# A change to a kernel

A Trainium2 kernel in Tile. Each change is traced through the code before it is run; then its result is given, and at the end why.

## The inputs

From the reference program:

~~~python
D_MODEL = 1024
BATCH = 1
SEQ = 2048
DEPTH = 1
MIX_WIDTH = D_MODEL
SB_WIDTH = D_MODEL // 2
SB_HEADS = 8
SB_HEAD_DIM = SB_WIDTH // SB_HEADS
POOL_WIDTH = MIX_WIDTH - SB_WIDTH
POOL_WINDOWS = (2, 4, 8, 16)
POOL_GROUPS = len(POOL_WINDOWS)
POOL_GROUP_DIM = POOL_WIDTH // POOL_GROUPS
IN_WIDTH = 3 * SB_WIDTH + POOL_WIDTH
D_FF = -(-8 * D_MODEL // (3 * 256)) * 256
Q_BLOCK = 128
N_MOD = 6
EPS = 1e-6
kernel_name = "hybrid_stickbreak_pool_block"
_drawn_inputs = setup_inputs
def setup_inputs(seed: int = 0) -> dict:
    key = jax.random.key(seed)
    ks = jax.random.split(key, 16)
    f32 = jnp.float32
    def nrm(k, shape, fan_in):
        return jax.random.normal(k, shape, f32) * fan_in ** -0.5
    def gain(k):
        return 1.0 + 0.05 * jax.random.normal(k, (DEPTH, D_MODEL), f32)
    return {
        "x": jax.random.normal(ks[0], (BATCH, SEQ, D_MODEL), f32),
        "c": jax.random.normal(ks[1], (BATCH, D_MODEL), f32),
        "w_cond": nrm(ks[2], (DEPTH, D_MODEL, N_MOD * D_MODEL), D_MODEL),
        "b_cond": 0.01 * jax.random.normal(ks[3], (DEPTH, N_MOD * D_MODEL), f32),
        "g_mix_pre": gain(ks[4]),
        "g_mix_post": gain(ks[5]),
        "w_in": nrm(ks[6], (DEPTH, D_MODEL, IN_WIDTH), D_MODEL),
        "w_pool": nrm(ks[7], (DEPTH, POOL_GROUPS, POOL_GROUP_DIM, POOL_GROUP_DIM), POOL_GROUP_DIM),
        "pool_scale": 1.0 + 0.1 * jax.random.normal(ks[8], (DEPTH, POOL_WIDTH), f32),
        "w_out": nrm(ks[9], (DEPTH, MIX_WIDTH, D_MODEL), MIX_WIDTH),
        "g_ffn_pre": gain(ks[10]),
        "g_ffn_post": gain(ks[11]),
        "w_gate": nrm(ks[12], (DEPTH, D_MODEL, D_FF), D_MODEL),
        "w_up": nrm(ks[13], (DEPTH, D_MODEL, D_FF), D_MODEL),
        "w_down": nrm(ks[14], (DEPTH, D_FF, D_MODEL), D_FF),
    }
def setup_inputs(seed=0):
    import zlib
    import numpy as np
    out = dict(_drawn_inputs(seed))
    spreads = {}
    factors = {'b_cond': 3.724}
    for name, (base, spread) in spreads.items():
        noise = np.random.default_rng([zlib.crc32(name.encode()), seed]).standard_normal(out[name].shape)
        drawn = base * np.exp(spread * noise) if base else spread * noise
        out[name] = __import__('jax').numpy.asarray(drawn.astype(out[name].dtype))
    for name, factor in factors.items():
        out[name] = (out[name] * factor).astype(out[name].dtype)
    return out
~~~

## The kernel

This version passes the check below. Parts that the changes do not touch are left out, as marked.

~~~python
import itertools
from contextlib import ExitStack
import concourse.bass as bass
import concourse.tile as tile
from concourse import mybir
from concourse.masks import make_identity
from concourse._compat import with_exitstack
F32 = mybir.dt.float32
F32R = mybir.dt.float32r
AF = mybir.ActivationFunctionType
ALU = mybir.AluOpType
ET = mybir.EngineType
PSUM = bass.MemoryType.PSUM
DRAM = bass.MemoryType.DRAM
P = 128
S = 2048
D = 1024
KC = D // P
HK = KC // 2
HEADS = 8
DH = 64
SBW = 512
NG = 4
DFF = 2816
NF = DFF // P
TB = 512
NTB = S // TB
NT = S // P
EPS = 1e-6
NEG = -1e30
LAG = 2
OFF = 7
# ... lines 33 to 38 stand in the diff
@with_exitstack
def block_kernel(ctx, tc, x, c, w_cond, b_cond, g_mix_pre, g_mix_post, w_in, w_pool,
                 pool_scale, w_out, g_ffn_pre, g_ffn_post, w_gate, w_up, w_down, out):
    nc = tc.nc
    xf = x[0]
    of = out[0]
    w_cond, w_in, w_out = w_cond[0], w_in[0], w_out[0]
    w_gate, w_up, w_down = w_gate[0], w_up[0], w_down[0]
    w_pool = w_pool[0]
    def raw(ap):
        return ap.bitcast(F32)
    def split(hi, lo, src, low=nc.vector):
        nc.scalar.copy(hi, src)
        low.tensor_tensor(lo, src, raw(hi), ALU.subtract)
    def rows(w):
        return w.rearrange("(kc p) n -> p kc n", p=P)
    def mm3(ps, terms, first=True, last=True):
        n = len(terms)
        for i, ((lh, ll), (rh, rl)) in enumerate(terms):
            nc.tensor.matmul(ps, lh, rh, start=first and i == 0, stop=False)
            nc.tensor.matmul(ps, lh, rl, start=False, stop=False)
            nc.tensor.matmul(ps, ll, rh, start=False, stop=last and i == n - 1)
    def open_pool(stack, name, bufs=1, side=None):
# ... lines 62 to 72 left out
    x1d = [dt(f"x1d{i}", [P, D]) for i in range(NT)]
    h2d = [dt(f"h2d{i}", [P, KC, P]) for i in range(NT)]
    ga = [{n: dt(f"ga{sb}{n}", [P, NF // 2, TB]) for n in ("a11", "a12", "s1", "s2", "s3", "s4", "a22")} for sb in range(2)]
# ... lines 76 to 78 left out
    wod = [dt(f"wod{k}", [2, P, D]) for k in range(KC)]
    gmd = dt("gmd", [P, D])
    gfd = dt("gfd", [P, D])
# ... lines 82 to 85 left out
    mods = {n: const.tile([P, KC], F32, tag=n, name=n) for n in ("am", "bm", "af", "bf")}
# ... lines 87 to 89 left out
    def rstd_of(pool, ss, name):
        v = pool.tile([P, 1], F32, tag="rs_v", bufs=2, name=f"{name}_v")
        nc.vector.tensor_scalar(v, ss, 1.0 / D, EPS, ALU.mult, ALU.add)
# ... lines 93 to 95 left out
    def modulated_t(pool, new_ps, xs, a, b, name):
        for half in range(2):
# ... lines 98 to 101 left out
            h32 = ft("tr", f"{name}_h{half}", (P, 4, P)) if pool is fx else pool.tile([P, 4, P], F32, tag="h32", bufs=4, name=f"{name}_h{half}")
            for j in range(4):
                kc = 4 * half + j
                if half:
                    nc.scalar.activation(h32[:, j, :], pt[:, j * P:(j + 1) * P], AF.Identity,
                                         bias=b[:, kc:kc + 1], scale=a[:, kc:kc + 1])
                else:
                    nc.vector.tensor_scalar(h32[:, j, :], pt[:, j * P:(j + 1) * P],
                                            a[:, kc:kc + 1], b[:, kc:kc + 1], ALU.mult, ALU.add)
            yield slice(4 * half, 4 * half + 4), h32
# ... lines 112 to 118 left out
    def psum(tag, bufs, name):
        return psp.tile([P, TB], F32, tag=tag, bufs=bufs, name=name)
    turn = [0]
    def mm_ps(name, alone=False):
        turn[0] += 1
        return z_ps(name) if turn[0] % 2 and not alone else mm_only(name)
    def bank_cycle(*tags):
        tags = itertools.cycle(tags)
        return lambda name: psum(next(tags), 1, name)
    z_ps, t_ps, av_ps, mm_only = bank_cycle("z0", "z1", "z2"), bank_cycle("w0", "w1"), bank_cycle("a0", "a1"), bank_cycle("mm")
    ident_r = c1.tile([P, P], F32R, tag="ident_r", name="ident_r")
    nc.vector.tensor_copy(ident_r, ident)
    ones = c1.tile([P, P], F32, tag="ones", name="ones")
    nc.vector.memset(ones, 1.0)
    one = ones[:, 0:1]
    ones_r = c1.tile([P, P], F32R, tag="ones_r", name="ones_r")
    nc.vector.tensor_copy(ones_r, ones)
# ... lines 136 to 145 left out
    cs = c1.tile([P, KC], F32, tag="cs", name="cs")
# ... lines 147 to 155 left out
    cond = open_pool(condst, "cond", bufs=2, side="right")
    ht = {}
    lows = []
    c_sb = cond.tile([P, KC], F32, tag="c", bufs=1, name="c_sb")
    nc.sync.dma_start(c_sb, c[0].rearrange("(p kc) -> p kc", p=P))
    vrows = cond.tile([P, P], F32, tag="vrows", bufs=1, name="vrows")
# ... lines 162 to 165 left out
    nc.scalar.activation(cs, c_sb, AF.Sigmoid)
    nc.vector.tensor_tensor(cs, cs, c_sb, ALU.mult)
# ... lines 168 to 171 left out
    def cond_load(part, kc, wc):
        nc.sync.dma_start(wc, wc_rows[:, kc, part * D:(part + 1) * D])
        return wc
    def cond_step(acc, kc, wc):
        if kc == 0:
            nc.vector.tensor_scalar_mul(acc, wc, cs[:, 0:1])
        else:
            nc.vector.scalar_tensor_tensor(acc, wc, cs[:, kc:kc + 1], acc, ALU.mult, ALU.add)
    def new_wc(name):
        return cond.tile([P, D], F32, tag="wc", bufs=4, name=name)
    def new_acc(part):
        return cond.tile([P, D], F32, tag="acc", bufs=2, name=f"acc{part}")
    def column_part(acc, part, dst):
        ps = t_ps(f"cp{part}")
        for kc in range(KC):
            nc.tensor.matmul(ps[:, kc:kc + 1], acc[:, kc * P:(kc + 1) * P], ones[:, 0:1],
                             start=True, stop=True)
        nc.vector.tensor_tensor(dst, ps[:, 0:KC], colv[:, part * KC:(part + 1) * KC], ALU.add)
    def plus_one_times(dst, g0):
        nc.vector.scalar_tensor_tensor(dst, dst, 1.0, colv[:, g0:g0 + KC], ALU.add, ALU.mult)
    def gate_part(acc, part, g_post, dst):
        hi, lo = (tokp.tile([P, D], F32R, tag=tag, name=f"gs{part}{tag}") for tag in ("xt", "xs"))
        split(hi, lo, acc)
        g = spare[:, 2 + part // 5]
        nc.sync.dma_start(g, g_post.partition_broadcast(P))
        for _ in range(4):
            yield
        for half in range(2):
            cols = slice(half * TB, (half + 1) * TB)
            ps = z_ps(f"gp{part}_{half}")
            nc.tensor.matmul(ps, ones_r, hi[:, cols], start=True, stop=False)
            nc.tensor.matmul(ps, ones_r, lo[:, cols], start=False, stop=True)
# ... lines 204 to 215 stand in the diff
                nc.scalar.mul(wc, wc, cs[:, kc:kc + 1])
                other = wc if kc == 6 else other
                if kc == 7:
                    nc.gpsimd.tensor_tensor(wc, wc, other, ALU.add)
                    last_sum[part] = wc
            if kc == 0 and part in (2, 5):
                nc.vector.tensor_tensor(acc[0:1, :], acc[0:1, :], b, ALU.add)
            yield
    def cond_end(part, acc):
# ... lines 225 to 231 stand in the diff
        else:
            column_part(acc, part, mods["bf" if part == 3 else "af"])
            if part == 4:
                plus_one_times(mods["af"], 56)
    def rest_of_cond():
        end = iter(())
        for part in (2, 3, 4, 5):
            acc = new_acc(part)
            for _ in cond_sums(part, acc):
                next(end, None)
                yield
            for _ in end:
                pass
            end = cond_end(part, acc)
        for _ in end:
            yield
    def normed_rows(tb, j, xs=None):
        t0 = tb * TB + j * P
        xt = tokp.tile([P, D], F32, tag="xt", name=f"xt{tb}_{j}")
        ss = tokp.tile([P, 1], F32, tag="ss", name=f"ss{tb}_{j}")
        if xs is None:
            xs = tokp.tile([P, D], F32, tag="xs", name=f"xs{tb}_{j}")
# ... lines 254 to 259 left out
        if tb == 1:
            return lambda: nc.scalar.mul(xs, xt, r) if j % 2 else nc.vector.tensor_scalar_mul(xs, xt, r)
        nc.vector.tensor_scalar_mul(xs, xt, r)
        return xs
    def tokens(tb, k, cols=slice(0, TB)):
        if tb == 1:
            both = ht[1][k // HK]
            return both[:, 0, k % HK, cols], both[:, 1, k % HK, cols]
        return ht[tb][0][:, k, cols], ht[tb][1][:, k, cols]
    def new_tokens(tb):
        pool = {0: ha, 2: hb, 3: ha}[tb]
        ht[tb] = (pool.tile([P, KC, TB], F32R, tag="hi", name=f"hth{tb}"),
                  pool.tile([P, KC, TB], F32R, tag="lo", name=f"htl{tb}"))
    def put_tokens(tb, j, xs):
        hi, lo = ht[tb]
        cols = slice(j * P, (j + 1) * P)
        for kcs, h32 in modulated_t(tokp, t_ps, xs, mods["am"], mods["bm"], f"x{tb}_{j}"):
            eng = nc.gpsimd if kcs.start == 0 else nc.vector
            def low(h=hi[:, kcs, cols], l=lo[:, kcs, cols], src=h32, eng=eng):
                nc.scalar.copy(h, src)
                eng.tensor_tensor(l, src, raw(h), ALU.subtract)
            lows.append(low)
            if len(lows) > 1:
                lows.pop(0)()
            yield
        if j == 3:
            lows.pop(0)()
# ... lines 287 to 294 left out
    def store_qk(tb, ps, dst, name):
        pool, tag, bufs = (tokp, "e", 2) if tb < 2 else (wst, "e", 1)
        both = pool.tile([P, 2, TB], F32R, tag=tag, bufs=bufs, name=f"{name}_{tb}")
        split(both[:, 0], both[:, 1], ps)
        nc.sync.dma_start(dst[tb].rearrange("l p t -> p l t"), raw(both))
    def pool_ops(tb, ps, g):
# ... lines 301 to 305 left out
        def take():
            if m is None:
                nc.scalar.copy(u[:, 16:], ps)
            else:
                nc.scalar.mul(u[:, 16:], ps, 1.0 / win)
                nc.scalar.copy(m, ps)
            if tb == 2:
                nc.scalar.mul(u[:, 0:16], halo[g], 1.0 / win)
# ... lines 314 to 316 left out
        yield take
        prev, step, ahead, n = u, 1, 1, 0
        while step < win:
            cur = up.tile([P, 16 + TB], F32, tag=f"us{n % 2}", name=f"us{g}_{tb}_{step}")
            yield lambda: (nc.gpsimd if attending else nc.vector).tensor_tensor(cur[:, ahead:], prev[:, ahead:],
                                                  prev[:, ahead - step:16 + TB - step], ALU.add)
            prev, step, ahead, n = cur, 2 * step, ahead + 2 * step, n + 1
        if m is None:
            m = up.tile([P, TB], F32, tag="um", name=f"um{g}_{tb}")
        def mean():
            if tb > 1:
                nc.gpsimd.tensor_tensor(m, prev[:, 16:], m, ALU.subtract)
                nc.sync.dma_start(mtd[tb][4 + g], m)
                return
            nc.vector.scalar_tensor_tensor(m, prev[:, 16:], 1.0 / win, u[:, 16:], ALU.mult, ALU.subtract)
            if tb == 0:
                first = up.tile([P, 16], F32, tag="uf", name=f"uf{g}")
                nc.vector.tensor_tensor(first[:, 0:win], prev[:, 16:16 + win], rcnt[:, 0:win], ALU.mult)
                nc.vector.tensor_tensor(m[:, 0:win], first[:, 0:win], u[:, 16:16 + win], ALU.subtract)
# ... lines 336 to 339 left out
    def run_small():
        if urgent:
            urgent.pop(0)()
        elif small:
            op = next(small[0], None)
            if op is None:
                small.pop(0)
# ... lines 347 to 350 left out
    def chunk_load(chunk, th, pair=None):
        kind, m = chunk
        nm = f"w{kind}{m}_{th}"
        w32 = wst.tile([P, KC, P], F32, tag="w32", name=f"{nm}_32")
        n0 = base[kind] + m * P
        nc.sync.dma_start(w32, rows(w_in)[:, :, n0:n0 + P])
        return (w32, *(pair or (wsp.tile([P, KC, P], F32R, tag="wh", name=f"{nm}_h"),
                                wsp.tile([P, KC, P], F32R, tag="wl", name=f"{nm}_l"))))
    def chunk_split(c, part):
        ks = slice(2 * part, 2 * part + 2)
        split(c[1][:, ks, :], c[2][:, ks, :], c[0][:, ks, :], nc.gpsimd)
    def pieces(th, chunks, tasks, loaded):
        loaded = dict(enumerate(loaded))
        todo = {}
        for n in {n: 0 for n, _ in tasks if n not in loaded}:
            at = KC * [n for n, _ in tasks].index(n)
            todo.setdefault(at + LOAD_AT[th], []).append((n, None))
            for part in range(4):
                todo.setdefault(at + SPLIT_AT[th][part], []).append((n, part))
        for at in sorted(at for at in todo if at < 0):
            for n, part in todo[at]:
                loaded[n] = chunk_load(chunks[n], th)
        for i, (n, tb) in enumerate(tasks):
            kind, m = chunks[n]
            ps = mm_ps(f"{kind}{m}_{tb}", attending)
            for k in range(KC):
                if k == 0 and th and todo.get(KC * i, [(0, 0)])[0][1] is None:
                    loaded[todo[KC * i][0][0]] = chunk_load(chunks[todo[KC * i][0][0]], th)
                    todo[KC * i].pop(0)
                w = loaded[n]
                mm3(ps, [((w[1][:, k, :], w[2][:, k, :]), tokens(tb, k))],
                    first=k == 0, last=k == KC - 1)
                for c, part in todo.get(KC * i + k, ()):
                    if part is None:
                        loaded[c] = chunk_load(chunks[c], th)
                    else:
                        chunk_split(loaded[c], part)
# ... lines 388 to 393 left out
    def take_chunk(chunk, tb, ps):
        kind, m = chunk
        if kind == "u":
            ops = pool_ops(tb, ps, m)
            urgent.append(next(ops))
            small.append(ops)
        else:
            urgent.append(lambda: store_qk(tb, ps, (qd if kind == "q" else kd)[m], f"{kind}{m}"))
    def v_pieces(wvs, pool):
        for tb in (1, 0, 2, 3):
            for j in range(4):
                ps = mm_ps(f"v{tb}_{j}")
                cols = slice(j * P, (j + 1) * P)
                for k in range(KC):
                    mm3(ps, [(tokens(tb, k, cols), (wvs[0][:, k, :], wvs[1][:, k, :]))],
                        first=k == 0, last=k == KC - 1)
                    if k == KC - 1:
                        urgent.append(lambda a=(tb, j, ps, pool): store_v(*a))
                    run_small()
                    yield
    def store_v(tb, j, ps, pool):
        ve = tokp.tile([P, HEADS, 2, DH], F32R, tag="e", bufs=2, name=f"ve{tb}_{j}")
        split(ve[:, :, 0, :], ve[:, :, 1, :], ps.rearrange("p (h d) -> p h d", d=DH))
        nc.sync.dma_start(vd[tb][j * P:(j + 1) * P], raw(ve.rearrange("p h l d -> p h (l d)")))
    def drain_small():
        while small or urgent:
            run_small()
    def weave(main, sides):
        done = [0] * len(sides)
        for n, _ in enumerate(main):
            for i, (ops, first, every) in enumerate(sides):
                if n >= first + done[i] * every:
                    done[i] += 1
                    next(ops, None)
        for ops, _, _ in sides:
            for _ in ops:
                pass
    chunks = [("q", 0), ("k", 0), ("q", 1), ("u", 0), ("k", 1), ("u", 1), ("q", 2), ("u", 2), ("k", 2),
              ("u", 3), ("q", 3), ("k", 3)]
    early = [hb.tile([P, 4, D], F32, tag=tag, name=f"early_{tag}") for tag in ("hi", "lo")]
    for g in range(NG):
        nc.gpsimd.memset(halo[g], 0.0)
    new_tokens(0)
    turned = hc.tile([P, KC, TB], F32, tag="hi", name="turned")
    wcs = hc.tile([P, 4, 2, TB], F32, tag="lo", name="wcs")
    loaded = []
    def row_load(tb, j):
        t0 = tb * TB + j * P
        nc.sync.dma_start(early[tb][:, j, :], xf[t0:t0 + P, :])
        return early[tb][:, j, :]
    ready = [row_load(0, j) for j in range(4)]
# ... lines 445 to 453 stand in the diff
            pt = t_ps(f"x0_{j}_pt{half}")
            for k in range(4):
                nc.tensor.transpose(pt[:, k * P:(k + 1) * P], ready[j][:, (4 * half + k) * P:(4 * half + k + 1) * P], ident)
            dst = turned[:, 4 * half:4 * half + 4, j * P:(j + 1) * P]
            src = pt.rearrange("p (k t) -> p k t", t=P)
            if half:
                nc.scalar.copy(dst, src)
            else:
                nc.vector.tensor_copy(dst, src)
    def sums_load(half, pair):
        two = wcs[:, pair]
        nc.sync.dma_start(two, wc_rows[:, 2 * pair:2 * pair + 2, halves[half]])
        wc = cond.tile([P, 2, TB], F32, tag="wc", bufs=4, name=f"wc1_{half}_{pair}")
        nc.sync.dma_start(wc, wc_rows[:, 2 * pair:2 * pair + 2, D + half * TB:D + (half + 1) * TB])
        return two, wc
    def sums_step(half, pair, two, wc):
# ... lines 470 to 498 stand in the diff
        nc.vector.scalar_tensor_tensor(am, am, 1.0, colv[:, 48 + 4 * half:52 + 4 * half], ALU.add, ALU.mult)
    def modulate(tb, kc, src):
        hi, lo = tokens(tb, kc)
        a, b = mods["am"][:, kc:kc + 1], mods["bm"][:, kc:kc + 1]
# ... lines 503 to 509 stand in the diff
    def turn1(kc):
        pt = t_ps(f"x1_{kc}")
        for j in range(4):
            nc.tensor.transpose(pt[:, j * P:(j + 1) * P], early1[j][:, kc * P:(kc + 1) * P], ident)
        modulate(1, kc, pt)
    first_ps = {}
    first_banks = {(0, 0): mm_only, (0, 1): av_ps, (1, 1): av_ps}
    def first_products(n, tb, *ks):
# ... lines 518 to 525 stand in the diff
    for pair in range(4):
        turn_rows(pair)
        sums_step(0, pair, *coming[pair])
    loaded += [chunk_load(chunks[n], 0) for n in range(2)]
    early1 = [row_load(1, j) for j in range(4)]
    coming = [sums_load(1, pair) for pair in range(2)]
    loaded.append(chunk_load(chunks[2], 0, [tokp.tile([P, KC, P], F32R, tag="xs", name=f"third{n}") for n in "hl"]))
    coming += [sums_load(1, pair) for pair in range(2, 4)]
    ht[1] = [hb.tile([P, 2, HK, TB], F32R, tag="hi", name="ht1a")]
# ... lines 535 to 540 stand in the diff
    first_products(0, 0, 0, 1)
    scales = [normed_rows(1, 0, early1[0]), normed_rows(1, 1, early1[1])]
    chunk_split(loaded[1], 0)
    chunk_split(loaded[1], 1)
    modulate0(2, 3)
    scales += [normed_rows(1, 2, early1[2]), normed_rows(1, 3, early1[3])]
    first_products(1, 0, 0, 1)
    first_products(0, 0, 2, 3)
    chunk_split(loaded[1], 2)
    chunk_split(loaded[1], 3)
    for scale in scales:
# ... lines 552 to 561 stand in the diff
    turn1(3)
    first_products(2, 0, 2, 3)
    sums_step(1, 2, *coming[2])
    first_products(0, 1, 0, 1)
    first_products(1, 1, 0, 1)
    sums_step(1, 3, *coming[3])
    first_products(0, 1, 2, 3)
    sums_end(1)
    first_products(1, 1, 2, 3)
    modulate0(4, 5)
    chunk_split(loaded[2], 2)
    chunk_split(loaded[2], 3)
    modulate0(6, 7)
    first_products(2, 1, 0, 1, 2, 3)
    ht[1].append(hc.tile([P, 2, HK, TB], F32R, tag="lo", name="ht1b"))
    loaded.append(chunk_load(chunks[3], 0, [tokp.tile([P, KC, P], F32R, tag="xt", name=f"fourth{n}") for n in "hl"]))
    for ks in ((4, 5), (6, 7)):
        for n in range(3):
            first_products(n, 0, *ks)
            if n < 2:
                turn1(ks[n])
            run_small()
    spare = hc.tile([P, 4, D], F32, tag="hi", name="spare")
    rest = rest_of_cond()
    for n in range(3):
        for ks in ((4, 5), (6, 7)):
            first_products(n, 1, *ks)
            run_small()
            next(rest)
            if n < 2:
                chunk_split(loaded[3], 2 * n + ks[0] // 6)
# ... lines 593 to 598 stand in the diff
                    pool.tile([P, KC, SBW], F32R, tag="wvl", bufs=1, name="wvl")))
        for j in range(4):
            cols = slice(j * P, (j + 1) * P)
            w32 = spare[:, j].rearrange("p (k n) -> p k n", k=KC)
            nc.sync.dma_start(w32, rows(w_in)[:, :, 2 * SBW + j * P:2 * SBW + (j + 1) * P])
            yield
            for part in range(4):
                ks = slice(2 * part, 2 * part + 2)
# ... lines 607 to 613 stand in the diff
        p32 = spare[:, 0].rearrange("p (k n) -> p k n", k=KC)
        nc.sync.dma_start(p32[:, 0:NG], w_pool.rearrange("g p n -> p g n"))
        yield
        for g in range(NG):
            wp.append([pool.tile([P, P], F32R, tag=f"wp{n}{g}", bufs=1, name=f"wp{n}{g}") for n in "hl"])
            pt = t_ps(f"wpt{g}")
            nc.tensor.transpose(pt[:, 0:P], p32[:, g], ident)
            nc.vector.tensor_scalar_mul(p32[:, g], pt[:, 0:P], colv[:, 64 + g:65 + g])
            yield
            split(*wp[g], p32[:, g])
            yield
    def out_weight_ops():
        w32 = hc.tile([P, KC, TB], F32, tag="hi", name="wo32")
        parts = hc.tile([P, 2, 4, TB], F32R, tag="lo", name="wo_parts")
        jobs = [(k, half) for k in (4, 5, 6, 7, 0, 1, 2, 3) for half in range(2)]
# ... lines 629 to 631 left out
        def store(i):
            k, half = jobs[i]
            for l in range(2):
                nc.sync.dma_start(wod[k][l][:, half * TB:(half + 1) * TB], raw(parts[:, l, i % 4]))
        for i in range(4):
            load(i)
        for _ in range(4):
            yield
        pss = {}
        for i in range(len(jobs) + 1):
            if i < len(jobs):
                split(parts[:, 0, i % 4], parts[:, 1, i % 4], w32[:, i % KC], (nc.gpsimd, nc.vector)[i % 2])
# ... lines 644 to 648 left out
            if i in pss:
                split(parts[:, 0, (i - 2) % 4], parts[:, 1, (i - 2) % 4], pss[i])
                store(i - 2)
                yield
            if i and jobs[i - 1][0] >= 4:
                pss[i + 1] = av_ps(f"wf{i}")
                mm3(pss[i + 1], [(wp[jobs[i - 1][0] - 4], (parts[:, 0, (i - 1) % 4], parts[:, 1, (i - 1) % 4]))])
# ... lines 656 to 658 left out
    def first_filler_ops():
        for part in range(4):
            chunk_split(first_filler, part)
# ... lines 662 to 668 left out
    def block_loads(h, tb):
# ... lines 670 to 675 left out
        for l in range(2):
            half = slice(l * DH, (l + 1) * DH)
            nc.sync.dma_start(raw(qt[half]), qd[hp][tb][:, r, :].rearrange("l d t -> d l t"))
            nc.sync.dma_start(raw(kt[half]), kd[hp][tb][l, r, :])
        nc.sync.dma_start(raw(vt), vd[tb][:, h, :].rearrange("(b p) e -> p b e", p=P))
# ... lines 681 to 683 left out
    def weights_step(u, i):
        h, tb, sc = u
# ... lines 686 to 689 left out
        z = z_ps(f"z{nm}")
# ... lines 691 to 699 left out
        scans.append((u, i, pr, sg, L, nm))
    def scan_step(u, i, pr, sg, L, nm):
        diag = u[1] == u[2]
        carry = carries.pop(i, None)
# ... lines 704 to 714 left out
        wss.setdefault(u, []).append(w)
    def turn_step(u, b):
        h, tb, sc = u
# ... lines 718 to 725 left out
        split(wh[:, lo0:], wl[:, lo0:], wt[:, lo0:])
        return wh, wl, lo0
    def values_step(u, b, wh, wl, lo0):
        h, tb, sc = u
        hp, j = h // 2, h % 2
        first = sc == tb and b == 0
        last = sc == 0 and b == 3
        if first:
# ... lines 734 to 736 left out
        nc.tensor.matmul(av[:, lo0:], vb, wh[:, lo0:], start=first, stop=False)
        nc.tensor.matmul(av[:, lo0:], vb, wl[:, lo0:], start=False, stop=last)
        if last:
            end = (h, tb) == (HEADS - 1, NTB - 1)
            o1 = (up if end else wsp).tile([P, TB], F32, tag="um" if end else "o1", bufs=1, name=f"o1_{h}_{tb}")
            nc.scalar.copy(o1, av)
# ... lines 743 to 745 left out
        h, tb, sc = u
# ... lines 747 to 752 left out
    def fillers():
        yield from pieces(1, chunks, tasks, [first_filler])
        while small or urgent:
# ... lines 756 to 767 left out
    for _ in range(START):
# ... lines 769 to 771 left out
    idle = psum("z2", 1, "idle")
    nc.vector.memset(idle, 0.0)
    z_ps, t_ps, av_ps, mm_only = bank_cycle(*('z0', 'z1')), bank_cycle(*('w0', 'w1', 'a1')), bank_cycle(*('a0',)), bank_cycle(*('mm',))
# ... lines 775 to 783 left out
    def mix_load(T):
        tb, cols = T // 4, slice((T % 4) * P, (T % 4 + 1) * P)
# ... lines 786 to 799 left out
    def mix_split(T, m32):
        mh = wsp.tile([P, KC, P], F32R, tag="wh", name=f"mh_{T}")
        ml = wsp.tile([P, KC, P], F32R, tag="wl", name=f"ml_{T}")
        for half in range(2):
            ks = slice(4 * half, 4 * half + 4)
            split(mh[:, ks], ml[:, ks], m32[:, ks])
        return T, mh, ml
    def mix_products(T, mh, ml):
        pss = []
        for nh in range(2):
            cs2 = slice(nh * TB, (nh + 1) * TB)
            pss.append(f_ps(f"mix{T}_{nh}"))
            for k in range(KC):
                mm3(pss[nh], [((mh[:, k, :], ml[:, k, :]), (wo[k][0][:, cs2], wo[k][1][:, cs2]))],
                    first=k == 0, last=k == KC - 1)
# ... lines 815 to 829 left out
    for n in range(len(steps) + OFF):
        if len(waiting) > LAG:
            values_step(*waiting.pop(0))
# ... lines 833 to 840 left out
        if n >= OFF:
            u, b = steps[n - OFF]
            waiting.append((u, b, *turn_step(u, b)))
# ... lines 844 to 848 left out
        for pool, here in ((hb, not wo and taken >= HB_FREE), (ha, len(wo) == 4 and fill is None)):
            if here:
                hi, lo = (pool.tile([P, 4, D], F32R, tag=tag, name=f"wo_{pool.name}{tag}")
# ... lines 852 to 871 left out
    NTS = SBT // P
    HF = NF // 2
    used = [0]
    def operand(name):
        used[0] += 1
        pool = fx if fx is not None and used[0] % (RB + 1) == 0 else ring
        return [pool.tile([P, TB], F32R, tag=f"w{n}", bufs=1 if pool is fx else RB, name=f"{name}_{n}") for n in "hl"]
# ... lines 879 to 883 left out
    def put(ops, n, cols, src, low=nc.vector):
# ... lines 885 to 914 left out
    def put_h2(T, xs, pool=None):
        i, second = T % NTS % HK, T % NTS >= HK
        cols = slice(i * P, (i + 1) * P)
        for kcs, h32 in modulated_t(pool or op, f_ps, xs, mods["af"], mods["bf"], f"f{T}"):
# ... lines 919 to 938 left out
    class Step:
        def __init__(self, pairs, split, mm, take=()):
            self.pairs, self.split, self.mm, self.take, self.ahead = pairs, split, mm, list(take), []
    def quarters(w32):
        return [w32[:, i, k:k + HK, :].rearrange("p k n -> p (k n)") for i in (0, 1) for k in (0, HK)]
    def matrix(kind, src, sb, j, take):
# ... lines 945 to 953 left out
        def s3():
            st["s3"] = ft("sr", f"{name}_s3")
            nc.gpsimd.tensor_tensor(st["s3"], st["a11"], st["s1"], ALU.subtract)
        def s1():
            nc.gpsimd.tensor_tensor(st["s1"], st["s1"], st["a22"], ALU.add)
        def s2():
            st["s2"] = ft("sr", f"{name}_s2")
            nc.gpsimd.tensor_tensor(st["s2"], st["s1"], st["a11"], ALU.subtract)
        def s4():
            st["s4"] = ft("sr", f"{name}_s4")
            nc.gpsimd.tensor_tensor(st["s4"], st["a12"], st["s2"], ALU.subtract)
        def plus(tag, ps, rest):
            t = ft("tr" if turn_back else tag, f"{tag}{name}")
            nc.vector.tensor_tensor(t, ps, rest, ALU.add)
            return t
        def take_p1(ps):
            st["p1"] = ft("tr" if turn_back else "cu" if sb == j == 0 and kind == "u" else "p1", f"p1{name}")
            nc.scalar.copy(st["p1"], ps)
# ... lines 972 to 975 left out
        def take_p5(ps):
            take(1, 1, ps, st["u3"])
            st["u4"] = plus("u4", ps, st["u2"])
        def step(w, t, after):
            def split_w():
                h, l = operand(f"{name}_{w}")
                split(h, l, st[w])
                st[w + "r"] = [x.rearrange("p (k n) -> p k n", k=HK) for x in (h, l)]
            def mm():
                st["ps"] = ps = f_ps(f"{t}_{name}")
                (wh, wl), (th, tl) = st[w + "r"], ops[t]
                mm3(ps, [((wh[:, k, :], wl[:, k, :]), (th[:, k, :], tl[:, k, :])) for k in range(HK)])
                return ps
            s = Step(1, split_w, mm)
            s.take = [(1, lambda: after(s.ps))]
            return s
        r = [step("a11", "b11", take_p1),
             step("a12", "b21", lambda ps: take(0, 0, ps, st["p1"])),
# ... lines 994 to 996 left out
             step("a22", "t4", lambda ps: take(1, 0, ps, st["u3"])),
             step("s4", "b22", lambda ps: take(0, 1, ps, st["u4"]))]
        short = 3 if turn_back and kind == "g" else 5
        r[0].ahead = [(5 if short == 3 else 8, load), (short, s3), (short, s1),
                      (short - 1, s2), (-4 if sb == j == 0 else 1, s4)]
        return r
    def gate_up(sb, j):
        ss = {}
        def take_gate(i, tb, ps, rest):
            s = ss[i, tb] = ft("s", f"s{sb}_{j}_{i}{tb}")
            nc.vector.tensor_tensor(s, ps, rest, ALU.add)
            nc.scalar.activation(s, s, AF.Silu)
        def keep(n, s):
            nc.sync.dma_start(ga[sb][n][:, j, :], s)
        def take_up(i, tb, ps, rest):
            s = ss[i, tb]
            u = ft("cu", f"cu{sb}_{j}_{i}{tb}")
            nc.vector.tensor_tensor(u, ps, rest, ALU.add)
# ... lines 1015 to 1020 left out
            nc.gpsimd.tensor_tensor(s3, a11, s, ALU.subtract)
            keep("s3", s3)
            nc.gpsimd.tensor_tensor(s, s, a22, ALU.add)
            keep("s1", s)
            nc.gpsimd.tensor_tensor(s2, s, a11, ALU.subtract)
            keep("s2", s2)
            nc.gpsimd.tensor_tensor(s4, a12, s2, ALU.subtract)
# ... lines 1028 to 1030 left out
        if sb == 0 and j > 0:
            for i, at in [(j - 1, {HF - 2: 7, HF - 1: 1}.get(j, 10))] + [(j, 9)] * (j == HF - 1):
                for n, op in zip((8, 5, 4, 2, 0), down_sums(i)):
                    r[at].ahead.append((n, op))
        return r
    def combine(eng, b11, b12, b21, b22):
        for n, t, x, y, op in (("t3", b12, b22, b12, ALU.subtract), ("t2", b11, b12, b11, ALU.add),
                               ("t1", b22, b22, b11, ALU.subtract), ("t4", b21, b21, b11, ALU.subtract)):
            eng.tensor_tensor(t, x, y, op)
            yield n, t
    def down_sums(j):
        st = []
        def load():
            for i, n0 in ((j, 0), (j, TB), (j + HF, 0), (j + HF, TB)):
                st.append(ft("tr", f"wd{i}_{n0}"))
                nc.sync.dma_start(st[-1], w_down[i * P:(i + 1) * P, n0:n0 + TB])
            st.append(combine(nc.gpsimd, *st))
# ... lines 1048 to 1051 left out
    def raw_tokens(tags, sb, i):
        r = []
        for n, tag in enumerate(tags):
# ... lines 1055 to 1057 left out
            r.append(t)
        return r
    def late_operands():
        slots = ["tr"] * 4 + ["gs"] * 3 + ["u4"]
        todo = [(n, i) for n in LATE for i in range(HK)]
        raw = []
        def load():
            if len(raw) < len(todo):
                n, i = todo[len(raw)]
                t = ft(slots[len(raw) % len(slots)], f"{n}{i}_raw", (P, HK, P))
                nc.sync.dma_start(t, lated[n][i] if n in lated else h2d[HK + i][:, HK:KC, :])
                raw.append(t)
        for _ in slots:
            load()
        for m, (n, i) in enumerate(todo):
            put(ops, n, slice(i * P, (i + 1) * P), raw[m])
# ... lines 1074 to 1077 left out
        put_h2(*late.pop(0), fx)
        yield
    def token_operands():
        raw = raw_tokens(["sr"] * 4, 1, 0)
        yield
        for i in range(HK):
            cols = slice(i * P, (i + 1) * P)
            b11, b12, b21, b22 = raw
            for n, t in (("b11", b11), ("b21", b21), ("b22", b22)):
                put(ops, n, cols, t)
                yield
            for n, t in combine(nc.gpsimd, *raw):
                yield
                put(ops, n, cols, t)
            if i + 1 < HK:
                raw = raw_tokens(["sr"] * 4, 1, i + 1)
                yield
    def down(sb, dn):
# ... lines 1096 to 1099 left out
        def start():
            st["gf"] = gf = ft("gf", f"gf{sb}", (P, D))
            nc.sync.dma_start(gf, gfd)
            st["ss"] = dn().tile([P, NTS, 2], F32, tag="fss", bufs=1, name=f"fss{sb}")
            for n in ("v", "u"):
                st[n] = [ft(slots.pop(0), f"y{sb}_{n}{i}") for i in range(HK)]
        def add_block(ps, i, j, g, w):
            cols = slice(i * P, (i + 1) * P)
            mm3(ps, [((g[0][:, cols], g[1][:, cols]), w)], first=j == 0, last=j == HF - 1)
        def phase(n, a, b, parts, held=0):
            if b[0] == "b":
                src = wd_rows[b[1] == "2"][:, :, (b[2] == "2") * TB:][:, :, 0:TB]
            else:
                src = td[b]
            ph = {}
            QF = 3 if n == "p1" else 4
# ... lines 1116 to 1122 stand in the diff
                    nc.sync.dma_start(t[:, 0:m], ga[sb][a][:, j:j + m, :])
                def load_w():
                    ph["w", j] = t = ft("tr", f"w{name}")
                    nc.sync.dma_start(t, src[:, j, :])
# ... lines 1127 to 1136 stand in the diff
                def mm():
                    if j == 0:
                        ph["ps"] = [f_ps(f"dn{sb}{n}_{i}") for i in range(HK)]
                    for i in range(HK):
                        add_block(ph["ps"][i], i, j, *ph[j])
                s = Step(2, split_gw, mm)
                if j % QF == 0:
                    s.ahead.append((5, load_g))
                s.ahead.append((5, load_w))
# ... lines 1146 to 1156 stand in the diff
                        for j in range(HF - held, HF):
                            add_block(ph["ps"][i], i, j, *ph[j])
                    after = [(i, f) for f in parts[:2]] + ([(i - 1, parts[3])] if i else []) + [(i, parts[2])]
                    after += [(i, parts[3])] * (i == HK - 1)
                    return Step(0, lambda: None, mm, [(1, lambda i=i, f=f: f(i, ph["ps"][i])) for i, f in after])
                r += [tail(i) for i in range(HK)]
            return r
        def add(t, ps, rest):
            nc.vector.tensor_tensor(t, ps, rest, ALU.add)
        def half_done(t, row, half, junk, eng=nc.gpsimd):
            nc.scalar.activation(junk, t, AF.Square, accum_out=st["ss"][:, row, half:half + 1])
            eng.tensor_tensor(t, t, st["gf"][:, half * TB:(half + 1) * TB], ALU.mult)
        def row_tile(tag, kind, row):
            if not sb:
                return ft(tag, f"{kind}{sb}_{row}{tag}")
            return dn().tile([P, TB], F32, tag=f"{kind}{tag}", bufs=NTS, name=f"{kind}{sb}_{row}{tag}")
        def fetch(row):
            st["x1", row] = [row_tile(tag, "x1b", row) for tag in ("cu", "s")]
            for half, t in enumerate(st["x1", row]):
                nc.sync.dma_start(t, x1d[sb * NTS + row][:, half * TB:(half + 1) * TB])
            if not sb:
                st["c", row] = c = ft("gs", f"cr{row}")
                nc.sync.dma_start(c, f0d[row])
        def norm(row):
            r = st["ss"][:, row, 0:1]
            nc.vector.tensor_tensor(r, r, st["ss"][:, row, 1:2], ALU.add)
            nc.vector.tensor_scalar(r, r, 1.0 / D, EPS, ALU.mult, ALU.add)
            nc.gpsimd.tensor_tensor(r, r, mhalf, ALU.pow)
        def finish(row, c):
            r = st["ss"][:, row, 0:1]
            T = sb * NTS + row
            x1 = st["x1", row]
            for half in (1, 0):
                if half or sb and row == HK - 1:
                    nc.vector.scalar_tensor_tensor(c[half], c[half], r, x1[half], ALU.mult, ALU.add)
                else:
                    nc.scalar.mul(c[half], c[half], r)
                    nc.gpsimd.tensor_tensor(c[half], c[half], x1[half], ALU.add)
                nc.sync.dma_start(of[T * P:(T + 1) * P, half * TB:(half + 1) * TB], c[half])
        def first_half(row, ps, rest):
            c = st["c", row] = row_tile("gs", "c", row)
            add(c, ps, rest)
        def first_half_done(row, ps):
            c = st["c", row]
            half_done(c, row, int(row >= HK), ps)
            if not sb:
                nc.sync.dma_start(f0d[row], c)
        def p1(i, ps):
            nc.scalar.copy(st["u"][i], ps)
# ... lines 1206 to 1211 left out
        def p6(i, ps):
            add(st["u"][i], ps, st["u"][i])
        def p7(i, ps):
            add(st["v"][i], ps, st["u"][i])
# ... lines 1216 to 1222 left out
        def p4(i, ps):
            add(st["v"][i], ps, st["v"][i])
# ... lines 1225 to 1244 left out
        r[0].ahead.append((0, start))
# ... lines 1246 to 1248 left out
    def halves():
# ... lines 1250 to 1254 left out
        def last():
# ... lines 1256 to 1258 left out
        for sb in range(2):
            for j in range(HF):
                r += gate_up(sb, j)
            d = down(sb, lambda sb=sb: pools[sb])
            d[0].ahead.insert(0, (0, last if sb else switch))
# ... lines 1264 to 1268 left out
    ahead = {}
    for n, s in enumerate(steps):
        for k, do in s.ahead:
            ahead.setdefault(max(n - k, -1), []).append(do)
    split_to = 0
    def split_up_to(n):
        nonlocal split_to
        while split_to < len(steps) and sum(s.pairs for s in steps[n:split_to + 1]) <= PAIRS:
            steps[split_to].split()
            split_to += 1
    late = []
    def produce(T):
        nonlocal fx, split_to
        if T == SEQUENCE[-1]:
            ahead[-1].pop(0)()
            while split_to < 2:
                steps[split_to].split()
                split_to += 1
        if T not in mixed:
            for _ in mix_products(*mix_split(*mix_add(*mix_load(T)))):
                pass
# ... lines 1290 to 1292 left out
    for n, T in enumerate(SEQUENCE):
        late.append((T, after_mix(T)))
        if T != SEQUENCE[-1]:
            produce(SEQUENCE[n + 1])
        if len(late) > 1:
            put_h2(*late.pop(0))
# ... lines 1299 to 1305 left out
    for do in ahead.pop(-1):
        do()
    for n, s in enumerate(steps):
        for do in ahead.get(n, []):
            do()
        s.ps = s.mm()
        split_up_to(n)
        for do in takes.pop(n, []):
# ... lines 1314 to 1328 left out
def kernel(**inputs):
# ... lines 1330 to 1334 left out
    for name in _INS:
        a = _np.ascontiguousarray(inputs[name])
        arrays[f"in_{name}_dram"] = a
        args.append(nc.dram_tensor(f"in_{name}_dram", a.shape, mybir.dt.from_np(a.dtype), kind="ExternalInput").ap())
# ... lines 1339 to 1343 left out
~~~

## The check

Each version is built for the chip and then run in the instruction-level simulator with its race detector on. The run must end, and the outputs must be finite and agree with the reference within bounds. A version can fail by a data race, a semaphore race, a deadlock, NaN or inf, wrong values, a read of memory that it has not written, or a refusal by the build. The simulator fills memory that was never written with NaN and refuses most reads of bytes that still belong to an earlier tile. Tile gives a tile its slot at its first write; tiles of one tag take their slots in the order in which the code first writes them, while other ready work may be reordered; a deadlock over slots is found when the kernel is built. The race detector takes semaphore waits and drains, with what follows from them, as order. Queue order serves between TensorE's matmuls and transposes, except in the row-tile case below; on another engine it does not order a compute instruction's write after an earlier compute instruction's read, whatever the distance. It also counts as data races, when nothing orders them, two engines on one PSUM bank and 32-partition quadrant, reads included; two matmuls from different row tiles of one tiling mode into one bank and quadrant; and two Pool instructions in which different Q7 cores both read or both write the same 16 partitions, the cores being counted from each operand's start partition. A wait on an engine's compute instruction covers its earlier compute instructions. Most reads of SBUF or PSUM bytes last written under another tensor's name are refused, padding included.

## Change 1, to the kernel above

~~~diff
--- before.py
+++ after.py
@@ -33,6 +33,7 @@
 PRB = 6
 FT = {"sr": 4, "p1": 1, "u2": 2, "u3": 2, "u4": 1, "cu": 2, "s": 6, "gs": 3, "tr": 4, "gf": 1}
 PAIRS, HELD = 6, 4
+HELD_AT = (20, 12)
 RB = PAIRS - 1
 LOAD_AT = (-20, -8)
 SPLIT_AT = ((-14, -11, -8, -5), (-8, -6, -4, -2))
@@ -204,12 +205,16 @@
             nc.vector.tensor_tensor(g[:, cols], g[:, cols], ps, ALU.mult)
         nc.sync.dma_start(dst, g)
     last_sum = {}
+    ahead_wc, coming_wc = [(part, kc) for part in (2, 3, 4, 5) for kc in range(KC)], []
     def cond_sums(part, acc):
         if part in (2, 5):
             b = cond.tile([1, D], F32, tag="brow", bufs=1, name=f"br{part}")
             nc.sync.dma_start(b, b_cond[0:1, part * D:(part + 1) * D])
         for kc in range(KC):
-            wc = cond_load(part, kc, new_wc(f"wc{part}_{kc}") if kc < 6 else spare[:, kc - 6])
+            while ahead_wc and len(coming_wc) <= 4:
+                p, k = ahead_wc.pop(0)
+                coming_wc.append(cond_load(p, k, new_wc(f"wc{p}_{k}") if k < 6 else spare[:, k - 6]))
+            wc = coming_wc.pop(0)
             if kc < 6:
                 cond_step(acc, kc, wc)
             else:
@@ -225,7 +230,7 @@
         yield
         yield
         nc.vector.tensor_tensor(acc, acc, last_sum.pop(part), ALU.add)
-        for _ in range(1 if part in (2, 5) else 4):
+        for _ in range(1 if part in (2, 5) else 6):
             yield
         if part in (2, 5):
             yield from gate_part(acc, part, *((g_mix_post, gmd) if part == 2 else (g_ffn_post, gfd)))
@@ -445,9 +450,9 @@
     for j in range(4):
         normed_rows(0, j, ready[j])
     acc0 = new_acc(0)
-    sums = z_ps("am")
+    sums = [z_ps("am")]
     row = cond.tile([1, TB], F32, tag="brow", bufs=1, name="am_row")
-    acc1 = cond.tile([P, 2, TB], F32, tag="acc", bufs=2, name="acc1")
+    acc1 = cond.tile([P, D], F32, tag="acc", bufs=2, name="acc1")[:, 0:TB]
     halves = [slice(half * TB, (half + 1) * TB) for half in range(2)]
     def turn_rows(j):
         for half in range(2):
@@ -470,29 +475,21 @@
         for kk in range(2):
             kc = 2 * pair + kk
             cond_step(acc0[:, halves[half]], kc, two[:, kk])
-            if not half:
-                nc.tensor.matmul(sums[0:1, :], cs[:, kc:kc + 1], wc[:, kk], start=kc == 0, stop=kc == KC - 1)
-            elif not kk:
-                cond_step(acc1[:, 0], kc, wc[:, kk])
+            if not half or kk:
+                nc.tensor.matmul(sums[half][0:1, :], cs[:, kc:kc + 1], wc[:, kk], start=kc == half, stop=kc == KC - 1)
             else:
-                nc.scalar.mul(wc[:, kk] if pair else acc1[:, 1], wc[:, kk], cs[:, kc:kc + 1])
-                if pair:
-                    nc.gpsimd.tensor_tensor(acc1[:, 1], acc1[:, 1], wc[:, kk], ALU.add)
+                cond_step(acc1, kc, wc[:, kk])
     def sums_end(half):
         ks = slice(4 * half, 4 * half + 4)
-        if not half:
-            nc.scalar.copy(row, sums[0:1, :])
-        else:
-            nc.vector.tensor_tensor(acc1[:, 0], acc1[:, 0], acc1[:, 1], ALU.add)
+        nc.scalar.copy(row, sums[half][0:1, :])
         ps = t_ps(f"am_columns{half}")
         for kc in range(4 * half, 4 * half + 4):
             nc.tensor.matmul(ps[:, KC + kc:KC + kc + 1], acc0[:, kc * P:(kc + 1) * P], ones[:, 0:1], start=True, stop=True)
         for kc in range(4 * half, 4 * half + 4):
             cols = slice(kc % 4 * P, (kc % 4 + 1) * P)
             if half:
-                nc.tensor.matmul(ps[:, kc:kc + 1], acc1[:, 0, cols], ones[:, 0:1], start=True, stop=True)
-            else:
-                nc.tensor.matmul(ps[:, kc:kc + 1], row[0:1, cols], ones[0:1, 0:1], start=True, stop=True)
+                nc.tensor.matmul(ps[:, kc:kc + 1], acc1[:, cols], ones[:, 0:1], start=True, stop=False)
+            nc.tensor.matmul(ps[:, kc:kc + 1], row[0:1, cols], ones[0:1, 0:1], start=not half, stop=True)
         am, bm = mods["am"][:, ks], mods["bm"][:, ks]
         nc.vector.tensor_tensor(bm, ps[:, KC + 4 * half:KC + 4 * half + 4], colv[:, ks], ALU.add)
         nc.vector.tensor_tensor(am, ps[:, ks], colv[:, KC + 4 * half:KC + 4 * half + 4], ALU.add)
@@ -503,7 +500,7 @@
         h32 = tokp.tile([P, TB], F32, tag="h32", bufs=4, name=f"h{tb}_{kc}")
         nc.scalar.activation(hi, src, AF.Identity, bias=b, scale=a)
         nc.vector.tensor_scalar(h32, src, a, b, ALU.mult, ALU.add)
-        (nc.gpsimd, nc.vector)[kc % 2].tensor_tensor(lo, h32, raw(hi), ALU.subtract)
+        (nc.gpsimd, nc.vector)[kc % 2 or (tb, kc) == (0, 0)].tensor_tensor(lo, h32, raw(hi), ALU.subtract)
     def modulate0(*ks):
         for kc in ks:
             modulate(0, kc, turned[:, kc, :])
@@ -518,8 +515,13 @@
         if (n, tb) not in first_ps:
             first_ps[n, tb] = first_banks.get((n, tb), z_ps)(f"first{n}_{tb}")
         ps = first_ps[n, tb]
-        for k in ks:
-            mm3(ps, [((loaded[n][1][:, k, :], loaded[n][2][:, k, :]), tokens(tb, k))], first=k == 0, last=k == KC - 1)
+        if ks == (0, 1):
+            for part in range(3):
+                for k in ks:
+                    nc.tensor.matmul(ps, loaded[n][1 + part % 2][:, k, :], tokens(tb, k)[part // 2], start=k == part == 0, stop=False)
+        else:
+            for k in ks:
+                mm3(ps, [((loaded[n][1][:, k, :], loaded[n][2][:, k, :]), tokens(tb, k))], first=False, last=k == KC - 1)
         if ks[-1] == KC - 1:
             take_chunk(chunks[n], tb, ps)
     coming = [sums_load(0, pair) for pair in range(4)]
@@ -535,6 +537,7 @@
     chunk_split(loaded[0], 0)
     chunk_split(loaded[0], 1)
     sums_end(0)
+    sums.append(psum("z0", 1, "am_late"))
     chunk_split(loaded[0], 2)
     chunk_split(loaded[0], 3)
     modulate0(0, 1)
@@ -552,10 +555,10 @@
         scale()
     sums_step(1, 0, *coming[0])
     first_products(1, 0, 2, 3)
+    chunk_split(loaded[2], 0)
+    chunk_split(loaded[2], 1)
     turn1(0)
     turn1(1)
-    chunk_split(loaded[2], 0)
-    chunk_split(loaded[2], 1)
     sums_step(1, 1, *coming[1])
     first_products(2, 0, 0, 1)
     turn1(2)
@@ -593,6 +596,8 @@
     tasks = [(n, tb) for n in range(3, len(chunks)) for tb in range(2)]
     wvs = []
     def v_weight_ops():
+        for _ in rest:
+            pass
         condst.close()
         pool = open_pool(pro, "wv", bufs=2, side="right")
         wvs.extend((pool, pool.tile([P, KC, SBW], F32R, tag="wvh", bufs=1, name="wvh"),
@@ -607,7 +612,7 @@
                 split(wvs[1][:, ks, cols], wvs[2][:, ks, cols], w32[:, ks, :])
                 yield
     weave(pieces(0, chunks, tasks, loaded),
-          [(rest, 0, 2.9), (v_weight_ops(), 104, 1.9)])
+          [(rest, 0, 3.2), (v_weight_ops(), 112, 1.6)])
     drain_small()
     def pool_map_ops():
         pool = wvs[0]
@@ -1116,7 +1121,7 @@
             def chunk(j):
                 name = f"{sb}{n}_{j}"
                 def load_g():
-                    m = min(QF, HF - j)
+                    m = min(QF, HF - held - j)
                     t = (ring, fx)[len(quads) % 2].tile([P, 4, TB], F32, tag="w32", bufs=1, name=f"g{name}")
                     quads.append(t)
                     ph["gq", j // QF] = t
@@ -1127,10 +1132,7 @@
                 def split_gw():
                     pairs = []
                     for kind, s in (("g", ph["gq", j // QF][:, j % QF, :]), ("w", ph["w", j])):
-                        if j >= HF - held:
-                            pair = [dn().tile([P, TB], F32R, tag=f"{kind}k{l}", bufs=held, name=f"{kind}{name}{l}") for l in "hl"]
-                        else:
-                            pair = operand(f"{kind}{name}")
+                        pair = operand(f"{kind}{name}")
                         split(*pair, s)
                         pairs.append(pair)
                     ph[j] = pairs
@@ -1146,11 +1148,24 @@
                 if j == HF - 1:
                     s.take = [(1 + m + (i if n == "p3" and m < 2 else 2 * i), lambda i=i, f=f: f(i, ph["ps"][i]))
                               for i in range(HK) for m, f in enumerate(parts)]
-                if held and j >= HF - held:
-                    s.mm = lambda: None
-                    s.take = []
                 return s
-            r = [chunk(j) for j in range(HF)]
+            def held_load():
+                for kind, rows_of in (("g", ga[sb][a]), ("w", src)):
+                    ph[kind] = t = dn().tile([P, held, TB], F32, tag=f"{kind}k", bufs=1, name=f"{kind}k{sb}{n}")
+                    nc.sync.dma_start(t, rows_of[:, HF - held:, :])
+            def held_chunk(j):
+                def split_gw():
+                    ph[j] = [[dn().tile([P, TB], F32R, tag=f"{kind}k{l}", bufs=held, name=f"{kind}{sb}{n}_{j}{l}") for l in "hl"]
+                             for kind in "gw"]
+                    for kind, pair in zip("gw", ph[j]):
+                        split(*pair, ph[kind][:, j - HF + held, :])
+                s = Step(0, lambda: None, lambda: None)
+                m = j - HF + held
+                s.ahead.append((HELD_AT[1] + j - 2 * m, split_gw))
+                if m == 0:
+                    s.ahead.append((HELD_AT[0] + j, held_load))
+                return s
+            r = [held_chunk(j) if j >= HF - held else chunk(j) for j in range(HF)]
             if held:
                 def tail(i):
                     def mm():
~~~

### Trace

1. Hunks in order.
 - `HELD_AT = (20, 12)`: a new constant.
 - `cond_sums`: up to five loads are issued ahead, in tag `wc` (bufs=4) and `spare[:, 0:2]`.
 - `cond_end`: four yields become six.
 - `sums` becomes a list of PSUM tiles, and `acc1` a `[P, D]` tile cut to `[P, 512]`.
 - `sums_step`, `sums_end`: odd `kc` of half 1 go through TensorE into `sums[1]`; `row` is used in both halves.
 - `modulate`: the engine for `(0, 0)` becomes VectorE.
 - `first_products`: a new product order for `ks == (0, 1)`; the other branch gets `first=False`.
 - `sums.append(psum("z0", 1, "am_late"))`: a new tile on bank tag `z0`.
 - `chunk_split(loaded[2], 0)` and `(…, 1)` move above `turn1(0)`.
 - `v_weight_ops` drains `rest`; the weave rates change.
 - `down`: held chunks get their own load and split, in tags `gk`/`wk` and `gkh` and so on.

2. Prefetch. At index i the loop fills `coming_wc` to five and pops one, so loads through i+4 are traced. At i=0 these are (2,0) to (2,4): five `wc` tiles on four slots. Can the fifth DMA wait for ever? Its slot needs the release of tile (2,0), read by `cond_step` at kc=0, which needs only its own load, `cs` and `acc`. No cycle.

3. `spare[:, 1]` is read late, by `last_sum.pop(part)` in `cond_end`. Could (3,7) be loaded over it first? `cond_end(2)` has two yields and then the add, so the add is traced at the third `next(end)`, after the body of index 10 = (3,2). That body traced loads through index 14 = (3,6), into `spare[:, 0]`, whose readers at kc=7 of part 2 (index 7) are earlier. Index 15 = (3,7) is traced at index 11, after the add. Tile tracks the write after the read. The gates use `spare[:, 2]` and `spare[:, 3]`. This closes.

4. With six yields, `column_part` for parts 3 and 4 is the ninth `next`. The next part gives eight, then `for _ in end: pass` finishes it before the following `new_acc`, so two `acc` slots suffice. `v_weight_ops` drains `rest` before `condst.close()`; `rest` is a separate generator and not running then, and later `next(ops, None)` calls are harmless.

5. Sums of half 1. `not half or kk` sends kc=1,3,5,7 to `sums[1]` with `start=kc == half`, so kc=1 starts and kc=7 stops. kc=0,2,4,6 go to `acc1`, where kc=0 writes with `tensor_scalar_mul`. In half 0, kc=0 starts. `sums[1]` is appended after `sums_end(0)` and before `sums_step(1, 0, …)`. The slot `z0` is free once `row` has copied `sums[0]`, assuming `am` took `z0`.

6. `sums_end(1)`: for each column, `acc1[:, cols]` has `start=True, stop=False`, then `row[0:1, cols]` has `start=False, stop=True`. The second follows directly, so the first's start leaves that column's bit set and the second adds. The next column's start clears only bits. The 128-row and 1-row operands both start at partition 0, so they are not two different row tiles of one mode. This closes.

7. `modulate`: `kc % 2 or (tb, kc) == (0, 0)` gives 0, 1, True or False, all valid indices. VectorE may do that SBUF subtraction.

8. `first_products`, branch `ks == (0, 1)`. Part 0 is high × high, part 1 low weight × high token, part 2 high weight × low token, for k=0 and 1. `start=k == part == 0` is true once, at the first matmul. The three terms match `mm3`.

9. The other branch now passes `first=False`, where before it was `first=k == 0`. Does any call contain k=0 without being exactly `(0, 1)`? The calls:
 - (0,0), (1,0), (2,0), (0,1), (1,1): each begins with `0, 1`, so each starts.
 - `first_products(2, 1, 0, 1, 2, 3)`: here `ks` is `(0, 1, 2, 3)`, which is not equal to `(0, 1)`. The else branch runs k=0,1,2,3 with `first=False`.
 The later `first_products(n, 1, *ks)` with n=2 uses (4,5) and (6,7), also in the else branch. So the group for chunk 2, token block 1, has 24 matmuls and none with `start=True`. The call is on an unchanged line and stays in the new version.

10. Which bank does that group have? `first_banks` lacks (2,1), so it is `z_ps`. The printed `z_ps` calls are `am`, then (1,0), (2,0), (2,1); with the cycle z0, z1, z2 and `am` on z0, (2,1) is on z0 again. If an unseen earlier call shifts the cycle, it is still a bank of the same cycle. On z0 the last matmuls were those of `am_late`, output `[0:1, 512]`, with `start` at kc=1. The Trainium skill's PSUM page states that a start clears the bank's bits over the quadrants written, and that any matmul write sets the bits of its columns, on trn2 for the whole 32-partition quadrant; a matmul without a start adds where the bit is set. So all 512 columns of partition 0, and by that page of partitions 0 to 31, have the bit set when the first k=0 matmul of (2,1) arrives.

11. What is added to? At partition 0 the bytes are those of `am_late`, another tile on the same slot. At partitions 1 to 31 the printed lines show no writer. The first matmul of (2,1) must therefore read old bytes of a released tile, or never-written ones, to add to them. The tile order on `z0` makes it wait for the release after `sums_end(1)`, so no race hides this. Nothing clears the bits in between: no start comes on this bank there, and the copy into `row` does not. Were the read not refused, q chunk 1 for tokens 512 to 1023 would hold an added modulation sum, or NaN.

12. Held chunks, briefly. HF=11 and held=4 leave j=0..6 for `load_g`; `min(QF, HF - held - j)` keeps the quads inside them. With the phase's step 0 at position b, the load is queued at b−20 and the splits at b−12+2m, so the load precedes them. Whether `dn()` is open that early depends on lines left out. The moved `chunk_split` calls still precede `first_products(2, 0, 0, 1)`, the first reader.

13. Weighing. The prefetch, the new sums and the weave changes close. The missing start at (2,1) is certain on every schedule, since it is fixed by the call's argument tuple. The forecast is that the accumulating matmul is caught reading bytes of `am_late` or bytes never written; wrong values or NaN are the nearest alternatives if that read is let through.

Verdict before the run: it reads memory that it has not written, or goes out of bounds (chance of passing: 4 in 100).

### Result

The version read memory that it had not written, or went out of bounds.

~~~text
RuntimeError: Attempt to read data for psum tensor first2_1_662 (id: 23) accessed memory that's potentially conflicting with
  - am_late_443 (line 121, id: 12)
~~~

## Trying a fix

Step 9 found this fault: the call with arguments 2, 1, 0, 1, 2, 3 takes the else branch, whose first=False gives the group no start. The message's first2_1_662 is that group's tile, and am_late_443 the earlier z0 tile of step 10. A repair must restore the start at k == 0.

~~~diff
--- before.py
+++ after.py
@@ -522,5 +522,5 @@
         else:
             for k in ks:
-                mm3(ps, [((loaded[n][1][:, k, :], loaded[n][2][:, k, :]), tokens(tb, k))], first=False, last=k == KC - 1)
+                mm3(ps, [((loaded[n][1][:, k, :], loaded[n][2][:, k, :]), tokens(tb, k))], first=k == 0, last=k == KC - 1)
         if ks[-1] == KC - 1:
             take_chunk(chunks[n], tb, ps)
~~~

With `first=k == 0` the group of chunk 2, token block 1 starts at its first matmul, so its bank's bits are cleared and nothing of the earlier tile is added. The calls with (2, 3), (4, 5) and (6, 7) stay without a start, and the (0, 1) branch keeps its own. No tile or count changes. The remaining risk is a second fault behind this one, above all in the held loads, whose pool and space rest on lines left out. Chance of passing: 85 in 100.

The patched version passed the check.

The run confirms that the restored start cures the fault; it was not made on a chip. The patch takes back one value of the change and adds no order. No other printed call needs mending: with `k == 0` false in their `ks`, the other calls of that branch still get no start. The held loads and the prefetch passed along with it, but no run tested either hunk alone.

## Why change 1 failed

The rule, from the PSUM page of the Trainium skill: a matmul without the start flag adds where the written-bit is set and overwrites where it is clear. Before the change, `first=k == 0` protected this line for every call here whose tuple contains 0, since each such tuple begins with 0.

A chip would be harmed too, by that page: partition 0 would receive the modulation sums added to the query chunk, with no error raised. The earlier write also sets the bit on the rest of the 32-partition quadrant, so partitions 1 to 31 would add onto stale data (not run).

The trace in hindsight. The forecast of the trace was right, by the right cause. Steps 9 and 10 decided it.

Step 7 is wrong in one detail: `kc % 2 or (tb, kc) == (0, 0)` never gives 0, because `0 or` yields the comparison, so the values are 1, True and False. Its conclusion, that every index is valid, stands.

Step 10's bank order allowed for left-out calls of `z_ps`; the message settles which tile came earlier. Step 12 left it open whether `dn()` is available early enough; the patched version keeps those lines and passed, so that doubt closes for the check. The patched version also keeps the prefetch and the split sums of steps 2 to 6, and the weave rates.

To carry over. When a change special-cases one argument tuple and fixes the start flag to false in the other branch, list every call's tuple and check that the first matmul of each accumulation group still has the flag set, or writes where the bits are known to be clear or the data known to be zero.
